# A change to a kernel

A Trainium2 kernel in raw Bass. Each change is traced through the code before it is run; then its result is given, and at the end why.

## The inputs

From the reference program:

~~~python
D_MODEL = 1024
BATCH = 1
SEQ = 512
DEPTH = 1
CTX_LEN = 256
GRID_W = 64
EPS = 1e-6
HEAD_DIM = 64
ROPE_THETA = 10000.0
ATT_HEADS = 8
ATT_KV_HEADS = 2
ATT_GROUP = ATT_HEADS // ATT_KV_HEADS
WINDOW = 128
ATT_BLOCK = 128
ATT_Q_W = ATT_HEADS * HEAD_DIM
ATT_KV_W = ATT_KV_HEADS * HEAD_DIM
SSM_HEADS = 8
SSM_HEAD_DIM = 64
SSM_INNER = SSM_HEADS * SSM_HEAD_DIM
SSM_GROUPS = 2
SSM_STATE = 64
SSM_CONV = 3
SSM_CHUNK = 128
SSM_BC_W = SSM_GROUPS * SSM_STATE
SSM_XBC_W = SSM_INNER + 2 * SSM_BC_W
DT_MIN = 0.001
DT_MAX = 0.1
FNET_GROUPS = 8
FNET_GROUP_DIM = 64
FNET_WIDTH = FNET_GROUPS * FNET_GROUP_DIM
SCONV_WIDTH = 512
SCONV_K = 3
N_BRANCHES = 4
BRANCH_W = 512
IN_SIZES = (ATT_Q_W, ATT_KV_W, ATT_KV_W, SSM_INNER, SSM_XBC_W, 2 * SSM_HEADS, FNET_WIDTH, 3 * SCONV_WIDTH)
IN_PROJ_W = sum(IN_SIZES)
N_EXPERTS = 32
N_EXPERT_GROUPS = 8
EXPERTS_PER_GROUP = N_EXPERTS // N_EXPERT_GROUPS
TOP_K = 2
D_EXPERT = 512
EXPERT_BLOCK = 128
~~~

The reference program's inputs, by name, type and shape:

~~~text
x: float32 [1, 512, 1024]
c: float32 [1, 1024]
ctx: float32 [1, 256, 1024]
c_ctx: float32 [1024]
norm1_w: float32 [1, 1024]
norm2_w: float32 [1, 1024]
w_ada: float32 [1, 1024, 6144]
b_ada: float32 [1, 6144]
w_in: float32 [1, 1024, 4112]
attn_sink: float32 [1, 8]
ssm_conv_w: float32 [1, 3, 768]
ssm_conv_b: float32 [1, 768]
ssm_dt_bias: float32 [1, 2, 8]
ssm_a_log: float32 [1, 2, 8]
ssm_d: float32 [1, 8]
ssm_norm_w: float32 [1, 512]
sconv_w: float32 [1, 3, 512]
w_gate: float32 [1, 1024, 4096]
b_gate: float32 [1, 4096]
w_branch: float32 [1, 4, 512, 1024]
w_o: float32 [1, 1024, 1024]
w_router: float32 [1024, 32]
router_bias: float32 [32]
moe_w1: float32 [1, 32, 1024, 512]
moe_w3: float32 [1, 32, 1024, 512]
moe_w2: float32 [1, 32, 512, 1024]
final_norm_w: float32 [1024]
~~~

## The kernel

This version passes the check below. Parts that the changes do not touch are left out, as marked.

~~~python
from contextlib import ExitStack
import numpy as np
import concourse.bass as bass
from concourse import mybir
F32 = mybir.dt.float32
FR = mybir.dt.float32r
I32 = mybir.dt.int32
U32 = mybir.dt.uint32
ALU = mybir.AluOpType
ACT = mybir.ActivationFunctionType
AX = mybir.AxisListType
P = 128
D, KD = 1024, 8
S, NCH = 512, 4
# ... lines 15 to 18 left out
NE, NG, EPG = 32, 8, 4
BLK = 128
SLOTS = 3
MAXH = 2 * S // (BLK // 2 + 1)
MAXU = SLOTS * MAXH
UNIT = 4096
# ... lines 25 to 27 left out
HALF = BLK // 2
NTAB = 2 * (MAXU + 6)
UM = 3 * NTAB
UM_N = UM + 5
EARLY = 2
E0 = NE // 2
VD = P + 16
NCOS = S // 2 + 1
C_ID, C_LE, C_GE, C_LT, C_GT, C_ONE, C_PERM, C_BD, C_MASK = 0, 128, 256, 384, 512, 640, 768, 896, 1152
# ... lines 37 to 41 left out
R_DTB, R_ALOG, R_D, R_SINK, R_RB, R_IE, R_IG, R_IB, R_IH = 0, 16, 32, 40, 48, 80, 112, 120, 248
R_N = 376
MIX_ORDER = (3, 2, 0, 1)
def timeline():
# ... lines 46 to 92 left out
    for i, n in enumerate(MIX_ORDER):
        if i == 3:
            t += [x for x in ssm if x]
            ssm = []
        for d in range(8):
# ... lines 98 to 104 stand in the diff
    if k in ("xbc", "xbcc"):
        return "xbc", s[1]
    if k in ("k", "kc"):
        return (k[0],)
# ... lines 109 to 134 left out
def bank_plan(steps):
    used, plan, rot = {}, {}, 0
    for s in steps:
# ... lines 138 to 141 left out
        elif k in ("gate", "proj", "O"):
# ... lines 143 to 147 left out
        elif k == "h2tr":
            b = 3 + s[1] % 2 * 2
        elif k in ("V", "T"):
            b = 5
        elif k in ("xtr", "btr", "F", "ytr"):
            b = 3 + s[1] % 2 * 4
        elif k in ("G", "y") and s[1] >= 2:
# ... lines 155 to 157 left out
        elif k == "ssq2" or s == ("mod", 0):
# ... lines 159 to 163 left out
        elif k in ("ynorm", "macc", "zk", "rtk", "dt"):
            continue
        elif k == "mr":
            b = 4 + s[1]
        elif k == "z":
            b = 3 + s[1]
        elif k == "rt":
# ... lines 171 to 180 stand in the diff
        plan[s] = (b, used[b])
        if k == "S" and len(head(2 * s[1])[3]) > 4:
            used[2] = used.get(2, 0) + 1
            plan["S5", s[1]] = (2, used[2])
# ... lines 185 to 197 left out
class Tally:
    def __init__(self, eng):
        self.eng, self.count, self.last = eng, {}, None
    def __call__(self, sem, value=None):
        n = self.count.get(sem.name, 0) + 1 if value is None else value
        self.count[sem.name] = n
        self.last = (sem, n)
        return sem, 1
# ... lines 206 to 209 left out
def build(nc, xT, ctxT, adaw, stream, consts, cossin, dft, cols, rows, wv, wrt, umap, wa, wb, w2, h2d, ybuf, gfin, out):
    ctx = ExitStack()
    BASE = 16512
    def at(name, off, shape, dt=F32):
        return nc.alloc_sbuf_tensor_at(name, shape, dt, offset=BASE + off)
# ... lines 215 to 267 left out
    CT = at("CT", 193728, [P, C_N])
# ... lines 269 to 272 left out
    RW = at("RW", o, [P, R_N]); o += up(R_N * 4)
    gf_at = [o]
    rsx = at("rsx", o, [P, S]); macc = [at("macc0", o, [P, S]), at("macc1", 170176, [P, S])]; mtmp = at("mtmp", o, [P, S]); o += up(2048)
    mods = at("mods", o, [P, 48, 2]); o += up(384)
# ... lines 277 to 290 left out
    ering = at("ering", 0, [P, SLOTS, 3, UNIT])
    sqs = at("sqs", 98304, [P, 4, S])
    hA = at("hA", 131072, [P, KD, S])
    h2t = at("h2t", 114688, [P, NCH, D])
    m0 = SLOTS * 3 * UNIT * 4
    dg = at("dg", 106496, [P, D])
    Xr = at("Xr", 177344, [P, KD, NCH, P])
    G2 = at("G2", 193728 + C_MASK * 4, [P, S])
    gfr = [at("gfr0", gf_at[0], [P, S]), at("gfr1", gf_at[1], [P, S])]
    WR = at("WR", m0, [P, KD, NE]); m0 += 1024
    um = at("um", m0, [P, UM_N]); m0 += up(UM_N * 4)
    ru = at("ru", m0, [P, 2]); m0 += 32
    vrow = at("vrow", m0, [P, 2, NTAB]); m0 += up(2 * NTAB * 4)
    swk = at("swk", m0, [P, KD, NE]); g16 = at("g16", m0, [P, 4, NCH, 16]); m0 += 1024
    swv = at("swv", m0, [P, NE]); m0 += 128
    rst = at("rst", m0, [P, 2, NCH]); m0 += 32
    lg = at("lg", m0, [P, NCH, NE]); m0 += 512
    both = at("both", m0, [P, 2, NCH, NE]); sel = at("sel", m0, [P, NCH, NE]); m0 += 512
    selm = at("selm", m0, [P, NCH, NE]); m0 += 512
    oh = at("oh", m0, [P, 2, NCH, NE]); m0 += 1024
    asg = at("asg", m0, [P, NCH, NE]); m0 += 512
    w32 = at("w32", m0, [P, NCH, NE]); m0 += 512
    w32b = at("w32b", m0, [P, NCH, NE]); m0 += 512
    g8 = at("g8", m0, [P, 6, NCH, 8]); m0 += 768
    sml = at("sml", m0, [P, 16, NCH]); m0 += 256
    cnt = at("cnt", m0, [P, 4, NE]); m0 += 512
    ucat = at("ucat", m0, [P, 4, 2 * NE]); m0 += 1024
    slotf = at("slotf", m0, [P, 2, NCH]); m0 += 32
    wts = at("wts", m0, [P, 2, NCH]); m0 += 32
    bex = at("bex", m0, [P, 2 * NE]); m0 += 256
# ... lines 321 to 327 stand in the diff
    tabt = at("tabt", m0, [P, NTAB], U32); m0 += up(NTAB * 4)
# ... lines 329 to 335 stand in the diff
    at_ = [at(f"at_{h}", m0 + 1024 * h, [P, S // 2]) for h in range(2)]; m0 += 2048
    assert m0 <= 177344, m0
    gat = at("gat", 0, [P, 2, NCH, D])
    fin = at("fin", 32768, [P, NCH, D])
    sq3 = at("sq3", 49152, [P, D])
    orow = at("orow", 53248, [P, NCH, D])
    rs3 = at("rs3", 69632, [P, 3, NCH])
    psum = ctx.enter_context(nc.psum_tensor("psum", [P, 8, 512], F32))
    def bk(b, n=1):
        return psum[:, b:b + n, :].rearrange("p b n -> p (b n)")
    steps = timeline()
    plan = bank_plan(steps)
    full = [ctx.enter_context(nc.semaphore(f"bank_full{i}")) for i in range(8)]
    empty = [ctx.enter_context(nc.semaphore(f"bank_read{i}")) for i in range(8)]
    def sem(name):
        return ctx.enter_context(nc.semaphore(name))
    x_in, c_in, const_in, cs_in, dft_in, small_in = map(sem, "x_in c_in const_in cs_in dft_in small_in".split())
    tile_in = [sem(f"tile_in{i}") for i in range(RING)]
    ada_tile = [sem(f"ada_tile{i}") for i in range(2)]
    ada_in = [sem(f"ada_in{i}") for i in range(4)]
    hi_ready, lo_ready, hhi_ready, hlo_ready, zk_done, mhi_ready, mlo_ready = map(
        sem, "hi_ready lo_ready hhi_ready hlo_ready zk_done mhi_ready mlo_ready".split())
    wv_in, macc_ready, sum_ready = sem("wv_in"), sem("macc_ready"), sem("sum_ready")
    x_again, wr_in, um_in = sem("x_again"), sem("wr_in"), sem("um_in")
    dve_c, act_c, pool_c = sem("dve_chain"), sem("act_chain"), sem("pool_chain")
    sq_ready, silu_e, sil_ready = map(sem, "sq_ready silu_e sil_ready".split())
    hm_ready, h_ready, padz = map(sem, "hm_ready h_ready padz".split())
    conv_done, tanh_done, xbc_ready, rope_ready = map(sem, "conv_done tanh_done xbc_ready rope_ready".split())
    dt_abs, dt_exp, dta_ready, ea_ready, wdd_ready, cds_ready = map(sem, "dt_abs dt_exp dta_ready ea_ready wdd_ready cds_ready".split())
    z_tanh, fodd_ready = sem("z_tanh"), sem("fodd_ready")
    smax_ready, exp_done, prob_ready = sem("smax_ready"), sem("exp_done"), sem("prob_ready")
    xdd_ready, am_ready, xd_ready = map(sem, "xdd_ready am_ready xd_ready".split())
    m_ready, gm_ready, y_done, ysq_done, ystd, ynorm_done = map(sem, "m_ready gm_ready y_done ysq_done ystd ynorm_done".split())
    bhi_ready, blo_ready = sem("bhi_ready"), sem("blo_ready")
    gate_done, merge_done = sem("gate_done"), sem("merge_done")
    xt_full, xs_ready, h_full, sig_ready, a1_done, act_ready = [
# ... lines 372 to 378 stand in the diff
    fin_ready, xrow_full, xrow_ready, gf_in, dg_ready, std3, out_ready, out_done, lg_ready, slot_ready = map(
        sem, "fin_ready xrow_full xrow_ready gf_in dg_ready std3 out_ready out_done lg_ready slot_ready".split())
    sq2_ready, ha_ready, sum2_ready, half_ready = map(sem, "sq2_ready ha_ready sum2_ready half_ready".split())
    sq7_ready, swk_ready, rst_ready = map(sem, "sq7_ready swk_ready rst_ready".split())
    rexp, asg_ready, pa_ready, bex_ready, oneb_ready, route_done = map(
        sem, "rexp asg_ready pa_ready bex_ready oneb_ready route_done".split())
# ... lines 385 to 392 left out
    for i_, s_ in enumerate(steps):
        x_ = tile_of(s_)
# ... lines 395 to 426 left out
    def job_full(eng, s):
        b, n = plan[s]
        eng.wait_ge(full[b], n)
    def job_read(eng, s):
        b, n = plan[s]
        eng.wait_ge(empty[b], n)
    def claim(eng, s):
        b, n = plan[s]
        if n > 1:
            eng.wait_ge(empty[b], n - 1)
        return b
# ... lines 438 to 443 left out
    def _(sp):
        sp.dma_start(QC[:, :], cols).then_inc(small_in, 16)
        sp.dma_start(RW[:, :], rows).then_inc(small_in, 16)
# ... lines 447 to 481 left out
        def early(u, k):
            sp.dma_start(ering[:, u, k, :], weights[k][E0 + u]).then_inc(w_in[u][k], 16)
        def chosen(j, k, e):
            sp.dma_start(ering[:, j, k, :], weights[k][bass.ds(e, 1), :, :].rearrange("a p n -> (a p) n")
                         ).then_inc(w_in[j][k], 16)
# ... lines 487 to 494 left out
        for c in range(NCH):
            job_read(sp, ("h2tr", c))
            sp.dma_start(h2d[c * P:(c + 1) * P, :], h2t[:, c, :]).then_inc(h2_out, 16)
        job_full(sp, ("bexp",))
        sp.wait_ge(route_done, 1)
        job_full(sp, ("g2",))
# ... lines 501 to 508 stand in the diff
        with sp.Fori(0, ROUNDS) as i:
            for j in range(SLOTS):
                u = i * SLOTS + j + SLOTS
                with sp.If(u < n):
                    e = sp.value_load(brow[0:1, bass.ds(u, 1)], min_val=0, max_val=NE - 1)
                    for k in range(3):
                        if k < 2:
                            sp.wait_ge(w13_free, i * SLOTS + j + 1)
                        else:
                            sp.wait_ge(y_full[0], i * SLOTS + j + 1)
                        chosen(j, k, e)
        nh = sp.value_load(nbk[0:1, 0:1], min_val=0, max_val=MAXU)
        for h, last in enumerate((n, nh)):
            sp.wait_ge(y_out[h], last * 16 + 16)
            sp.sem_inc(rows_home, 1)
# ... lines 524 to 531 left out
    def _(pe):
        def mm(out, lhsT, rhs, start, stop):
            return nc.tensor.matmul(out, lhsT, rhs, start=start, stop=stop)
        ID = CT[:, C_ID:C_ID + P]
        def three(out, w_hi, w_lo, h_hi, h_lo, start, stop):
# ... lines 537 to 542 stand in the diff
                o = (4 * u + j) * 2
                ins = mm(bk(0)[:, o:o + 2], modrow[:, u, j * P:j * P + P], QC[:, Q_SUM:Q_SUM + 2], True, True)
            return ins
        def split_there(x):
            pe.wait_ge(hi_ready, split_index[x] + 1)
            pe.wait_ge(lo_ready, split_index[x] + 1)
        def project(s, cols, x, ctx_side):
            b = claim(pe, s)
# ... lines 551 to 555 left out
            return ins.then_inc(full[b], 1)
        for s in steps:
            k0 = s[0]
            if k0 in ("ssq", "ssqc"):
                if k0 == "ssq":
                    pe.wait_ge(const_in, 16)
                b = claim(pe, s)
                pe.wait_ge(sum_ready, 1 if k0 == "ssq" else 2)
                if k0 == "ssq":
                    ins = mm(bk(b), CT[:, C_ONE:C_ONE + P], sq[:, 0, :], True, True)
                else:
                    for i in range(2):
                        ins = mm(bk(b)[:, 0:SC], CT[:, C_ONE:C_ONE + P], sq[:, KD, i * SC:i * SC + SC], i == 0, i == 1)
                ins.then_inc(full[b], 1)
            elif k0 == "mod" and s[1]:
                b = claim(pe, s)
                pe.wait_ge(macc_ready, 4 * s[1])
                for j in range(4):
                    ins = mm(bk(b)[:, 2 * j:2 * j + 2], macc[s[1] % 2][:, j * P:j * P + P], CT[:, C_ONE:C_ONE + 2], True, True)
                ins.then_inc(full[b], 1)
            elif k0 == "mr":
                b = claim(pe, s)
# ... lines 578 to 587 left out
                ins.then_inc(full[b], 1)
            elif k0 == "mod":
                to_columns(3).then_inc(full[0], 1)
# ... lines 591 to 600 left out
            elif k0 in ("v", "vc"):
# ... lines 602 to 608 left out
                ins.then_inc(full[b], 1)
            elif k0 == "zk":
                split_there(s)
                hi, lo = hi_place(s), lo_place(s)
                for c in range(NCH):
# ... lines 614 to 618 left out
                    if s[1] == 3:
                        ins.then_inc(full[b], 1)
                if s[1] < 3:
                    ins.then_inc(zk_done, 1)
            elif k0 == "rot":
                b = claim(pe, s)
                job_read(pe, ("k",) if s[1] == 0 else ("q", s[1] - 1))
                mm(bk(b), CT[:, C_PERM:C_PERM + P], ropet[:, s[1] % 2, :], True, True).then_inc(full[b], 1)
            elif k0 == "dec":
# ... lines 628 to 634 left out
                ins.then_inc(full[b], 1)
            elif k0 == "xtr":
# ... lines 637 to 641 left out
                ins.then_inc(full[b], 1)
            elif k0 == "btr":
# ... lines 644 to 647 left out
                ins.then_inc(full[b], 1)
            elif k0 == "V":
# ... lines 650 to 657 left out
                ins.then_inc(full[b], 1)
            elif k0 == "F":
# ... lines 660 to 667 left out
                ins.then_inc(full[b], 1)
            elif k0 == "st":
# ... lines 670 to 678 left out
                ins.then_inc(full[b], 1)
            elif k0 == "G":
# ... lines 681 to 683 left out
                mm(bk(b)[:, 0:P], xbcT[g * 64:g * 64 + 64, 4, o:o + P], xbcT[g * 64:g * 64 + 64, 5, o:o + P],
                   True, True).then_inc(full[b], 1)
            elif k0 == "seg":
# ... lines 687 to 690 left out
                mm(bk(b), CT[:, m:m + P], Am[:, d, :], True, True).then_inc(full[b], 1)
            elif k0 == "yoff":
# ... lines 693 to 699 left out
                ins.then_inc(full[b], 1)
            elif k0 == "y":
# ... lines 702 to 709 left out
                ins.then_inc(full[b], 1)
            elif k0 == "ytr":
# ... lines 712 to 716 left out
                ins.then_inc(full[b], 1)
            elif k0 == "S":
# ... lines 719 to 724 left out
                for i, c in enumerate(keys):
# ... lines 726 to 733 left out
                    if i == 3:
                        ins.then_inc(full[plan[s][0]], 1)
                    if i == 4:
                        ins.then_inc(full[plan["S5", p][0]], 1)
            elif k0 == "T":
# ... lines 739 to 745 left out
                ins.then_inc(full[b], 1)
            elif k0 == "O":
# ... lines 748 to 757 left out
                ins.then_inc(full[b], 1)
# ... lines 759 to 761 left out
            elif k0 == "proj":
# ... lines 763 to 782 left out
                ins.then_inc(full[b], 1)
            elif k0 == "wo":
# ... lines 785 to 794 left out
                ins.then_inc(full[b], 1)
            elif k0 == "ssq2":
# ... lines 797 to 799 left out
                for c in range(NCH):
                    for q in (0, KD - 1):
                        ins = mm(bk(b)[:, 2 * c:2 * c + 2], sqs[:, sq_tile(q), c * P:c * P + P], CT[:, C_ONE:C_ONE + 2], q == 0, q > 0)
                ins.then_inc(full[b], 1)
            elif k0 == "sw":
                b = claim(pe, s)
                pe.wait_ge(swk_ready, 1)
                for k in range(KD):
                    ins = mm(bk(b)[:, 0:NE], CT[:, C_ONE:C_ONE + P], swk[:, k, :], k == 0, k == KD - 1)
                ins.then_inc(full[b], 1)
            elif k0 == "rtk":
                k = s[1]
                b = claim(pe, ("rt",)) if k == 0 else plan[("rt",)][0]
# ... lines 813 to 816 left out
                for c in range(NCH):
                    ins = mm(bk(4 + c)[:, 0:NE], hA[:, k, c * P:c * P + P], WR[:, k, :], k == 0, k == KD - 1)
                if k == KD - 1:
                    ins.then_inc(full[b], 1)
            elif k0 == "h2tr":
                b = claim(pe, s)
                c = s[1]
                if c == 0:
                    job_read(pe, ("rt",))
                for k in range(KD):
                    ins = nc.tensor.transpose(bk(b, 2)[:, k * P:k * P + P], hA[:, k, c * P:c * P + P], ID)
                ins.then_inc(full[b], 1)
            elif k0 == "g2":
                b = claim(pe, s)
                pe.wait_ge(dg_ready, 1)
                for q in range(2):
                    ins = mm(bk(b)[q * HALF:q * HALF + HALF, :], CT[:, C_ONE:C_ONE + HALF], dg[:, q * S:q * S + S], True, True)
                ins.then_inc(full[b], 1)
            elif k0 == "cnt":
                b = claim(pe, s)
                pe.wait_ge(asg_ready, 1)
                ones = CT[:, C_ONE:C_ONE + P]
                rank = bk(b)[:, NE:NE + NCH * NE]
                mm(rank, CT[:, C_LT:C_LT + P], asg[:, :, :].rearrange("p c n -> p (c n)"), True, False)
# ... lines 841 to 846 stand in the diff
                mm(bk(b)[0:1, 0:P], bec[:, 0:1], ID, True, True).then_inc(full[b], 1)
            elif k0 == "tab":
                b = claim(pe, s)
                for i in range(8):
# ... lines 851 to 905 stand in the diff
                        with pe.If(i < nh):
                            up_and_gate(1, j, i + 1, here)
# ... lines 908 to 915 stand in the diff
                    down(0, j, u + 1, here)
        for c in range(NCH):
            b = 2 + c % 2 * 2
            if c >= 2:
                pe.wait_ge(xrow_ready, c - 1)
            for k in range(KD):
                ins = nc.tensor.transpose(bk(b, 2)[:, k * P:k * P + P], H[:, k, c * P:c * P + P], ID)
            ins.then_inc(xrow_full, 1)
    @block.scalar
    def _(act):
# ... lines 926 to 930 left out
        A(ea[:, :], RW[:, R_ALOG:R_ALOG + 16], ACT.Exp).then_inc(*t(ea_ready))
# ... lines 932 to 944 left out
        for s in steps:
# ... lines 946 to 949 left out
            if k0 in ("ssq", "ssqc"):
# ... lines 951 to 953 left out
                A(out[:, :], bk(b)[:, 0:n], ACT.Sqrt, scale=1.0 / D, bias=QC[:, Q_EPS:Q_EPS + 1]).then_inc(*t(empty[b], plan[s][1]))
# ... lines 955 to 958 left out
            elif s == ("mod", 0):
                for w, dst in enumerate((Hx, hcx)):
                    for k in range(KD):
                        act.wait_ge(hm_ready, w * KD + k + 1)
                        A(dst[:, k, :], dst[:, k, :], ACT.Identity, bias=mods[:, k, w:w + 1]).then_inc(*t(h_ready))
# ... lines 964 to 1121 left out
            elif k0 == "ssq2":
                b, _n = plan[s]
                job_full(act, s)
                A(rst[:, 0, :], bk(b)[:, 0:8].rearrange("p (c t) -> p c t", t=2)[:, :, 0], ACT.Sqrt, scale=1.0 / D,
                  bias=QC[:, Q_EPS:Q_EPS + 1]).then_inc(*t(empty[b], plan[s][1]))
            elif k0 == "h2tr":
# ... lines 1128 to 1130 left out
                A(h2t[:, s[1], :], bk(b, 2), ACT.Copy, scale=rst[:, 1, s[1]:s[1] + 1]).then_inc(*t(empty[b], plan[s][1]))
            elif k0 == "g2":
                b, _n = plan[s]
                job_full(act, s)
                A(G2[:, :], bk(b), ACT.Copy).then_inc(*t(empty[b], plan[s][1]))
            elif k0 == "rt":
# ... lines 1137 to 1139 left out
            elif k0 == "tab":
                act.wait_ge(oneb_ready, 1)
                for i in range(8):
                    A(oneb[:, i, :], oneb[:, i, :], ACT.Copy, scale=QC[:, Q_DST + i:Q_DST + i + 1]).then_inc(*t(tab_ready))
        HB, AT, YB = [bk(2), bk(3)], [bk(4), bk(5)], [bk(6), bk(7)]
        def sigma(h, count):
            act.wait_ge(h_full[h], count)
            A(sg[h][:, :], HB[h][:, 0:S // 2], ACT.Sigmoid).then_inc(sig_ready[h], 1)
        def act_columns(h, count):
            act.wait_ge(at_full[h], count)
            A(at_[h][:, :], AT[h][:, 0:S // 2], ACT.Copy).then_inc(at_ready[h], 1)
        sigma(0, 1)
# ... lines 1152 to 1163 stand in the diff
                with act.If(u + 1 < n):
                    sigma(0, u + 2)
        for c in range(NCH):
            act.wait_ge(xrow_full, c + 1)
            A(Xr[:, :, c, :], bk(2 + c % 2 * 2, 2).rearrange("p (k n) -> p k n", k=KD), ACT.Copy).then_inc(xrow_ready, 1)
        A(sqw[:, :], QC[:, Q_EPS:Q_EPS + 1], ACT.Sqrt).then_inc(*t(act_c))
        for c in range(NCH):
# ... lines 1171 to 1174 left out
            A(rs3[:, 1, c:c + 1], rs3[:, 0, c:c + 1], ACT.Sqrt, scale=1.0 / D, bias=QC[:, Q_EPS:Q_EPS + 1]).then_inc(*t(std3))
    @block.vector
    def _(v):
        t = Tally(v)
        V_ = nc.vector
        def link(ins):
            ins.then_inc(*t(dve_c))
            t.settle()
        def TT(out, a, b, op):
            return V_.tensor_tensor(out, a, b, op)
# ... lines 1185 to 1206 left out
                                    ALU.mult).then_inc(*t(xbc_ready))
        def norm_probs(h):
            W = len(head(h)[3]) * P
            v.wait_ge(exp_done, 2 * h + 2)
# ... lines 1211 to 1216 stand in the diff
            v.wait_ge(sq_ready, first + 1)
            for k in range(first + 1, last):
                v.wait_ge(sq_ready, k + 1)
                ins = TT(sq[:, first, :], sq[:, first, :], sq[:, k, :], ALU.add)
# ... lines 1221 to 1224 left out
        for s in steps:
# ... lines 1226 to 1230 left out
            if k0 in ("ssq", "ssqc", "ssq2"):
                job_read(v, s)
                if k0 == "ssq2":
# ... lines 1234 to 1240 left out
            elif k0 == "sw":
                v.wait_ge(wr_in, 16)
                link(V_.memset(pa[:, 0, :], 0.0))
                link(V_.memset(pa[:, 0, E0:E0 + EARLY], -float(HALF) / P))
                link(V_.memset(ucat[:, 3, :], 0.0))
                link(V_.memset(ucat[:, 3, NE:NE + 1], float(EARLY)))
                TT(dg[:, :].rearrange("p (k n) -> p k n", k=KD), CT[:, C_ID:C_ID + P].unsqueeze(1).to_broadcast([P, KD, P]),
                   hb(mods[:, 40:48, 0], P), ALU.mult).then_inc(*t(dg_ready))
                TT(swk[:, :, :], WR[:, :, :], hb(mods[:, 24:32, 0], NE), ALU.mult).then_inc(*t(swk_ready))
                job_full(v, s)
                V_.tensor_copy(swv[:, :], bk(b)[:, 0:NE]).then_inc(*t(empty[b], plan[s][1]))
            elif s == ("mod", 0):
                job_full(v, s)
                TT(mods[:, 0:16, :], bk(b)[:, 0:32].rearrange("p (j w) -> p j w", w=2),
# ... lines 1255 to 1426 left out
            elif k0 == "seg":
# ... lines 1428 to 1431 left out
                TT(e3, e3, Gm[:, d, :].unsqueeze(1).to_broadcast([P, 4, P]), ALU.mult).then_inc(*t(m_ready))
            elif k0 == "yoff":
# ... lines 1434 to 1437 left out
                TT(y4, bk(b).rearrange("p (d h n) -> p d h n", d=2, h=4),
                   e4.unsqueeze(3).to_broadcast([P, 2, 4, HD]), ALU.mult).then_inc(*t(empty[b], plan[s][1]))
# ... lines 1440 to 1501 left out
            elif k0 == "rt":
# ... lines 1503 to 1511 left out
                link(TT(sel[:, :, :], lg[:, :, :], RW[:, R_RB:R_RB + NE].unsqueeze(1).to_broadcast([P, NCH, NE]), ALU.add))
# ... lines 1513 to 1522 left out
                def first_max(out, x, iota, tmp, sm):
                    n = x.shape[2]
                    link(V_.tensor_reduce(sm, x, AX.X, ALU.max))
                    link(TT(tmp, x, sm.unsqueeze(2).to_broadcast([P, NCH, n]), ALU.is_equal))
                    link(V_.scalar_tensor_tensor(tmp, tmp, -1000.0, iota.unsqueeze(1).to_broadcast([P, NCH, n]),
                                                 ALU.mult, ALU.add))
                    link(V_.tensor_reduce(sm, tmp, AX.X, ALU.min))
                    link(TT(out, tmp, sm.unsqueeze(2).to_broadcast([P, NCH, n]), ALU.is_equal))
                first_max(g8[:, 3], g8[:, 0], RW[:, R_IG:R_IG + 8], g8[:, 1], sml[:, 0])
# ... lines 1532 to 1534 left out
                def flat(x):
                    return x.rearrange("p c g -> p (c g)").unsqueeze(2).to_broadcast([P, NCH * 8, 4])
                link(TT(m4, s4, flat(g8[:, 3]), ALU.mult))
                link(TT(m4, m4, flat(g8[:, 4]), ALU.add))
                first_max(oh[:, 0], selm[:, :, :], RW[:, R_IE:R_IE + NE], w32[:, :, :], sml[:, 1])
                link(V_.scalar_tensor_tensor(selm[:, :, :], oh[:, 0], -1.0e31, selm[:, :, :], ALU.mult, ALU.add))
                first_max(oh[:, 1], selm[:, :, :], RW[:, R_IE:R_IE + NE], w32[:, :, :], sml[:, 1])
                TT(asg[:, :, :], oh[:, 0], oh[:, 1], ALU.add).then_inc(*t(asg_ready))
                t.settle()
                for c in range(NCH):
                    t.settle()
# ... lines 1546 to 1551 stand in the diff
                link(V_.tensor_scalar(hv, C[:, 0, :], float(HALF), None, ALU.is_gt))
                for q in range(1, S // BLK):
                    link(V_.scalar_tensor_tensor(hv, C[:, 0, :], float(q * BLK + HALF), hv, ALU.is_gt, ALU.add))
                link(V_.tensor_scalar(C[:, 1, :], hv, float(BLK), None, ALU.mult))
                link(TT(lt, C[:, 0, :], C[:, 1, :], ALU.is_gt))
# ... lines 1557 to 1562 left out
                link(V_.tensor_scalar(bex[:, :], ucat[:, 1, :], ru[:, 0:1], None, ALU.is_le))
                V_.tensor_reduce(bec[:, 0:1], bex[:, :], AX.X, ALU.add).then_inc(*t(bex_ready))
                link(TT(ucat[:, 2, :], ucat[:, 1, :], ucat[:, 0, :], ALU.subtract))
                hs, ls = ucat[:, 2, 0:NE], ucat[:, 2, NE:2 * NE]
                link(TT(C[:, 2, :], ls, hs, ALU.subtract))
# ... lines 1568 to 1578 stand in the diff
                link(TT(w32b[:, :, cols_], w32b[:, :, cols_], sdt[:, :, :], ALU.subtract))
                V_.scalar_tensor_tensor(w32b[:, :, :], w32b[:, :, :], float(BLK), rk, ALU.mult, ALU.add).then_inc(*t(empty[b], plan[s][1]))
                job_read(v, s)
                job_full(v, ("bexp",))
                link(V_.tensor_copy(brow[0:1, :], bk(plan[("bexp",)][0])[0:1, 0:P]))
# ... lines 1584 to 1586 left out
                link(V_.tensor_scalar(sde[0:1, 2:3], nh_[0:1, :], 1.0, float(SLOTS), ALU.max, ALU.mult))
                TT(nbk[0:1, 1:2], sde[0:1, 2:3], n_, ALU.max).then_inc(*t(route_done))
                def over_experts(x):
                    link(TT(both[:, :, :, :], oh[:, :, :, :], x.unsqueeze(1).to_broadcast([P, 2, NCH, NE]), ALU.mult))
                    return both[:, :, :, :].rearrange("p k c n -> p (k c) n")
                link(V_.tensor_reduce(slotf[:, :, :].rearrange("p k c -> p (k c)"), over_experts(w32b[:, :, :]), AX.X, ALU.add))
                sf = slotf[:, :, :].rearrange("p k c -> p (k c)")
                link(V_.tensor_copy(bpi[:, 0], sf))
                link(V_.tensor_scalar(bpi[:, 1], bpi[:, 0], HALF.bit_length() - 1, None, ALU.arith_shift_right))
                link(V_.tensor_copy(bpf[:, 1], bpi[:, 1]))
# ... lines 1597 to 1602 stand in the diff
                link(TT(vrow[:, 0], vrow[:, 0], vrow[:, 1], ALU.subtract))
                TT(oneb[:, :, :], vrow[:, 0].unsqueeze(1).to_broadcast([P, 8, NTAB]),
                   hb(bpf[:, 1], NTAB), ALU.is_equal).then_inc(*t(oneb_ready))
                link(V_.tensor_reduce(wts[:, :, :].rearrange("p k c -> p (k c)"), over_experts(lg[:, :, :]), AX.X, ALU.add))
                link(TT(sml[:, 2], wts[:, 0, :], wts[:, 1, :], ALU.add))
                link(V_.reciprocal(sml[:, 2], sml[:, 2]))
# ... lines 1609 to 1654 stand in the diff
        def rows_sum(c):
            v.wait_ge(gat_in[c], 16)
            v.wait_ge(xrow_ready, c + 1)
            f = fin[:, c, :].rearrange("p (k n) -> p k n", k=KD)
# ... lines 1659 to 1662 left out
        def rows_norm(c):
# ... lines 1664 to 1667 left out
            for q in range(2):
                o = slice(q * S, q * S + S)
# ... lines 1670 to 1677 left out
    def _(g_):
        t = Tally(g_)
        G_ = nc.gpsimd
        def hb(ap, n):
            return ap.unsqueeze(2).to_broadcast([P, ap.shape[1], n])
        seg_i = 0
        for s in steps:
            k0 = s[0]
            t.settle()
            if k0 == "st":
                d, k = s[1:]
                c = st_chunk[d][k]
                if s == ("st", 0, 0):
                    g_.wait_ge(wdd_ready, 1)
                    job_read(g_, ("z", 3))
# ... lines 1693 to 1698 left out
            elif k0 == "seg":
                c, g, d = s[1:]
                if (c, g) == (0, 0):
                    job_full(g_, ("F", 3))
                    g_.wait_ge(rope_ready, 5)
# ... lines 1704 to 1709 left out
                if g == 0:
                    if c:
                        job_full(g_, ("y", c - 1, 1))
# ... lines 1713 to 1715 left out
        g_.wait_ge(merge_done, 32)
        for h in range(2):
            G_.memset(xr[h][:, :], 0.0).then_inc(*t(xr_zero))
# ... lines 1719 to 1721 left out
        def gather_at(h, at_rows):
            g_.sem_inc(idx_used, 1)
            G_.indirect_dma_start(out=xr[h][:, :], out_offset=None, in_=token_half,
                                  in_offset=bass.IndirectOffsetOnAxis(ap=at_rows, axis=0),
                                  bounds_check=2 * S - 1, oob_is_err=False).then_inc(xr_in[h], 16)
        def gather(h, col, count):
            G_.tensor_copy(idx[:, h:h + 1], tabt[:, col]).then_inc(idx_ready[h], 1)
            g_.wait_ge(idx_ready[h], count - 1)
            gather_at(h, idx[:, h:h + 1])
        def scatter(h, rows_):
            g_.sem_inc(idx_used, 1)
            G_.indirect_dma_start(out=row_half, in_=rows_[:, :], in_offset=None,
                                  out_offset=bass.IndirectOffsetOnAxis(ap=idx[:, 2 + h:3 + h], axis=0),
                                  bounds_check=4 * S - 1, oob_is_err=False).then_inc(y_out[h], 16)
        def rows_home_at(h, col, count):
            g_.wait_ge(y_read[h], count)
            G_.tensor_copy(idx[:, 2 + h:3 + h], tabd[:, col]).then_inc(idx_ready[2 + h], 1)
            g_.wait_ge(idx_ready[2 + h], count)
            scatter(h, ysb[h])
        for h in range(2):
            G_.tensor_copy(idx[:, 2 + h:3 + h], QC[:, Q_DUMP:Q_DUMP + 1]).then_inc(idx_ready[2 + h], 1)
            g_.wait_ge(idx_ready[2 + h], 1)
            scatter(h, xr[h])
        for h in range(2):
            g_.wait_ge(y_out[h], 16)
# ... lines 1747 to 1774 stand in the diff
    ctx.close()
def constants():
    p, f = np.arange(P)[:, None], np.arange(P)[None, :]
    perm = np.zeros((P, P))
# ... lines 1779 to 1803 left out
def kernel(**inputs):
# ... lines 1805 to 1813 left out
    w_in = a["w_in"][0]
# ... lines 1815 to 1838 left out
        elif kind in ("bg", "cg", "sx"):
# ... lines 1840 to 1861 left out
        _np.zeros((P, 1), _np.float32), _np.arange(P, dtype=_np.float32)[:, None],
# ... lines 1863 to 1868 left out
        _np.arange(BLK, dtype=_np.float32), (_np.arange(BLK) % HALF).astype(_np.float32)])
# ... lines 1870 to 1873 left out
    ins = {"xT": xT, "ctxT": ctxT, "adaw": ada[:4], "stream": stream, "consts": consts, "cossin": cossin, "dft": dft, "cols": cols,
           "rows": rows, "wv": _np.concatenate([chan(v, KD), chan(dt, KD)], axis=2), "wrt": chan(a["w_router"], KD), "umap": umap, "wa": w13[:, 0], "wb": w13[:, 1], "w2": w2,
           "gfin": _np.broadcast_to(a["final_norm_w"][None, :], (P, D))}
    ins = {"in_" + k: _np.ascontiguousarray(v) for k, v in ins.items()}
# ... lines 1878 to 1886 left out
~~~

## The check

Each version is built for the chip and then run in the instruction-level simulator with its race detector on. The run must end, and the outputs must be finite and agree with the reference within bounds. A version can fail by a data race, a semaphore race, a deadlock, NaN or inf, wrong values, a read of memory that it has not written, or a refusal by the build. The simulator fills memory that was never written with NaN and refuses most reads of bytes that still belong to an earlier tile.

## Change 1, to the kernel above

~~~diff
--- before.py
+++ after.py
@@ -98,7 +98,8 @@
             t += [("gate", n, d)] + side() + side() + [("proj", n, d)] + side() + side()
     for d in range(8):
         t += [("wo", d)] + ([("sw",)] if d == 1 else []) + ([("rtk", d - 2)] if d > 1 else [])
-    t += [("rtk", 6), ("ssq2",), ("rtk", 7), ("rt",)] + [("h2tr", c) for c in range(NCH)] + [("g2",), ("cnt",), ("bexp",), ("tab",)]
+    t += [("rtk", 6), ("ssq2",), ("rtk", 7), ("rt",)] + [("h2tr", c) for c in range(NCH)] + [("g2",), ("cnt",), ("pick", 0), ("bexp",), ("pick", 1),
+                                                                   ("up0",), ("tab",)]
     return t
 def tile_of(s):
     k = s[0]
@@ -171,10 +172,12 @@
             b = 7
         elif k == "g2":
             b = 3
-        elif k == "cnt":
-            b = 2
-        elif k == "tab":
-            b = 2
+        elif k == "pick":
+            b = s[1]
+        elif k == "bexp":
+            b = 5
+        elif k == "up0":
+            continue
         else:
             b = 7
         used[b] = used.get(b, 0) + 1
@@ -321,7 +324,8 @@
     bec = at("bec", m0, [P, 2]); m0 += 32
     brow = at("brow", m0, [1, P], I32); m0 += 512
     nbk = at("nbk", m0, [1, 2], I32); m0 += 32
-    sde = at("sde", m0, [P, 4]); sdt = at("sdt", m0 + 32, [P, NCH, EARLY]); m0 += 64
+    sde = at("sde", m0, [P, 4]); sv = at("sv", m0 + 64, [P, NCH, EARLY]); m0 += 32
+    sdt = at("sdt", m0 + 32, [P, NCH, EARLY]); m0 += 64
     bpf = at("bpf", m0, [P, 4, 8]); m0 += 128
     bpi = at("bpi", m0, [P, 2, 8], I32); m0 += 64
     tabd = at("tabd", m0, [P, NTAB], U32); m0 += up(NTAB * 4)
@@ -329,7 +333,8 @@
     idx = at("idx", m0, [P, 4], U32); m0 += 32
     xr = [at(f"xr{h}", m0 + 2048 * h, [P, S]) for h in range(2)]; m0 += 4096
     pa = at("pa", m0, [P, NCH + 1, NE])
-    onep = at("onep", m0 + 2048, [P, 8, BLK]); oneb = at("oneb", m0 + 6144, [P, 8, NTAB])
+    ohs = at("ohs", 131072, [P, NCH, EARLY * HALF])
+    onep = at("onep", 131072 + 2048, [P, 8, BLK]); oneb = at("oneb", 131072 + 6144, [P, 8, NTAB])
     xs_ = [at(f"xs_{h}", m0 + 2048 * h, [P, S]) for h in range(2)]; m0 += 4096
     ysb = [at(f"ysb{h}", m0 + 2048 * h, [P, S]) for h in range(2)]; m0 += 4096
     sg = [at(f"sg{h}", m0 + 1024 * h, [P, S // 2]) for h in range(2)]; m0 += 2048
@@ -372,7 +377,7 @@
         [sem(f"{name}{h}") for h in range(2)] for name in "xt_full xs_ready h_full sig_ready a1_done act_ready".split()]
     at_full, at_ready, y_full, y_read, y_out, xr_in = [
         [sem(f"{name}{h}") for h in range(2)] for name in "at_full at_ready y_full y_read y_out xr_in".split()]
-    w13_free, xr_zero, idx_used, gathers_out, rows_home = map(sem, "w13_free xr_zero idx_used gathers_out rows_home".split())
+    w13_free, xr_zero, idx_used, ohs_ready, rows_home = map(sem, "w13_free xr_zero idx_used ohs_ready rows_home".split())
     idx_ready = [sem(f"idx_ready{q}") for q in range(4)]
     w_in = [[sem(f"w_in{j}_{k}") for k in range(3)] for j in range(SLOTS)]
     gat_in, h2_out, tab_ready = [sem(f"gat_in{c}") for c in range(NCH)], sem("h2_out"), sem("tab_ready")
@@ -501,8 +506,9 @@
         e = sp.value_load(brow[0:1, EARLY:EARLY + 1], min_val=0, max_val=NE - 1)
         chosen(EARLY, 0, e)
         sp.wait_ge(h2_out, 16 * NCH)
-        sp.wait_ge(gathers_out, 1)
+        job_full(sp, ("pick", 1))
         chosen(EARLY, 1, e)
+        job_full(sp, ("tab",))
         chosen(EARLY, 2, e)
         sp.wait_ge(route_done, 3)
         n = sp.value_load(nbk[0:1, 1:2], min_val=1, max_val=MAXU)
@@ -537,6 +543,41 @@
             mm(out, w_hi, h_hi, start, False)
             mm(out, w_hi, h_lo, False, False)
             return mm(out, w_lo, h_hi, False, stop)
+        XT, HB, AT, YB = [bk(0), bk(1)], [bk(2), bk(3)], [bk(4), bk(5)], [bk(6), bk(7)]
+        def tokens_in(h, count):
+            pe.wait_ge(xr_in[h], 16 * count)
+            for q in range(4):
+                ins = nc.tensor.transpose(XT[h][:, q * P:q * P + P], xr[h][:, q * P:q * P + P], ID)
+            ins.then_inc(xt_full[h], 1)
+        def up_and_gate(h, j, count, arrived_at, frees=False):
+            pe.wait_ge(xs_ready[h], count)
+            for k in range(KD):
+                if k % 4 == 0:
+                    pe.wait_ge(w_in[j][k // 4], arrived_at)
+                o = k % 4 * P + k // 4 * HALF
+                for c in range(2):
+                    w = (k % 4 * 2 + c) * S
+                    ins = mm(HB[h][c * HALF:c * HALF + HALF, :], xs_[h][:, o:o + HALF], ering[:, j, k // 4, w:w + S],
+                             k == 0, k == KD - 1)
+                    if frees and k + c == 0:
+                        ins.then_inc(w13_free, 1)
+            ins.then_inc(h_full[h], 1)
+        def act_turn(h, count):
+            pe.wait_ge(act_ready[h], count)
+            for q in range(2):
+                ins = nc.tensor.transpose(AT[h][:, q * P:q * P + P], sg[h][:, q * P:q * P + P], ID)
+            ins.then_inc(at_full[h], 1)
+        def down(h, j, count, arrived_at):
+            pe.wait_ge(at_ready[h], count)
+            pe.wait_ge(y_read[h], count)
+            pe.wait_ge(w_in[j][2], arrived_at)
+            for f in range(4):
+                o = f % 2 * P + f // 2 * HALF
+                for c in range(2):
+                    w = f * D + c * S
+                    ins = mm(YB[h][c * HALF:c * HALF + HALF, :], at_[h][:, o:o + HALF], ering[:, j, 2, w:w + S],
+                             f == 0, f == 3)
+            ins.then_inc(y_full[h], 1)
         def to_columns(u):
             job_read(pe, ("mr", u))
             for j in range(4):
@@ -841,6 +882,18 @@
                 pe.wait_ge(pa_ready, 1)
                 mm(rank, ones, pa[:, 0:NCH, :].rearrange("p c n -> p (c n)"), False, True)
                 mm(bk(b)[:, 0:NE], ones, pa[:, NCH, :], True, True).then_inc(full[b], 1)
+            elif k0 == "pick":
+                b = claim(pe, s)
+                pe.wait_ge(ohs_ready, 1)
+                for k in range(4):
+                    o = (s[1] * 4 + k) * P
+                    for c in range(NCH):
+                        if k == 0:
+                            job_read(pe, ("h2tr", c))
+                        ins = mm(bk(b)[:, k * P:k * P + P], h2t[:, c, o:o + P], ohs[:, c, :], c == 0, c == NCH - 1)
+                ins.then_inc(full[b], 1)
+            elif k0 == "up0":
+                up_and_gate(0, 0, 1, 16)
             elif k0 == "bexp":
                 b = claim(pe, s)
                 pe.wait_ge(bex_ready, 1)
@@ -851,55 +904,20 @@
                     pe.wait_ge(tab_ready, i + 1)
                     ins = mm(bk(b)[:, 0:NTAB], onep[:, i, :], oneb[:, i, :], i == 0, i == 7)
                 ins.then_inc(full[b], 1)
-        XT, HB, AT, YB = [bk(0), bk(1)], [bk(2), bk(3)], [bk(4), bk(5)], [bk(6), bk(7)]
-        def tokens_in(h, count):
-            pe.wait_ge(xr_in[h], 16 * count)
-            for q in range(4):
-                ins = nc.tensor.transpose(XT[h][:, q * P:q * P + P], xr[h][:, q * P:q * P + P], ID)
-            ins.then_inc(xt_full[h], 1)
-        def up_and_gate(h, j, count, arrived_at):
-            pe.wait_ge(xs_ready[h], count)
-            for k in range(KD):
-                if k % 4 == 0:
-                    pe.wait_ge(w_in[j][k // 4], arrived_at)
-                o = k % 4 * P + k // 4 * HALF
-                for c in range(2):
-                    w = (k % 4 * 2 + c) * S
-                    ins = mm(HB[h][c * HALF:c * HALF + HALF, :], xs_[h][:, o:o + HALF], ering[:, j, k // 4, w:w + S],
-                             k == 0, k == KD - 1)
-            ins.then_inc(h_full[h], 1)
-        def act_turn(h, count):
-            pe.wait_ge(act_ready[h], count)
-            for q in range(2):
-                ins = nc.tensor.transpose(AT[h][:, q * P:q * P + P], sg[h][:, q * P:q * P + P], ID)
-            ins.then_inc(at_full[h], 1)
-        def down(h, j, count, arrived_at):
-            pe.wait_ge(at_ready[h], count)
-            pe.wait_ge(y_read[h], count)
-            pe.wait_ge(w_in[j][2], arrived_at)
-            for f in range(4):
-                o = f % 2 * P + f // 2 * HALF
-                for c in range(2):
-                    w = f * D + c * S
-                    ins = mm(YB[h][c * HALF:c * HALF + HALF, :], at_[h][:, o:o + HALF], ering[:, j, 2, w:w + S],
-                             f == 0, f == 3)
-                    if h == 0 and f + c == 0:
-                        ins.then_inc(w13_free, 1)
-            ins.then_inc(y_full[h], 1)
         job_read(pe, ("g2",))
-        for c in range(NCH):
-            job_read(pe, ("h2tr", c))
         pe.wait_ge(route_done, 3)
-        tokens_in(0, 1)
-        up_and_gate(0, 0, 1, 16)
-        tokens_in(1, 1)
-        tokens_in(0, 2)
         nh = pe.value_load(nbk[0:1, 0:1], min_val=0, max_val=MAXU)
         n = pe.value_load(nbk[0:1, 1:2], min_val=1, max_val=MAXU)
+        act_turn(0, 1)
+        up_and_gate(0, 1, 2, 16, True)
+        tokens_in(0, 1)
+        tokens_in(1, 1)
+        down(0, 0, 1, 16)
+        pe.wait_ge(slot_ready, 1)
         with pe.Fori(0, ROUNDS) as i:
-            for j in range(SLOTS):
-                u = i * SLOTS + j
-                here, then = i * 16 + 16, i * 16 + 16 + 16 * (j == SLOTS - 1)
+            for q in range(SLOTS):
+                u, j = i * SLOTS + q + 1, (q + 1) % SLOTS
+                here, then = i * 16 + 16 * (1 + (q == 2)), i * 16 + 16 * (1 + (q > 0))
                 with pe.If(u < n):
                     act_turn(0, u + 1)
                     if j == SLOTS - 1:
@@ -908,8 +926,8 @@
                             tokens_in(1, i + 2)
                             act_turn(1, i + 1)
                     with pe.If(u + 1 < n):
-                        up_and_gate(0, (j + 1) % SLOTS, u + 2, then)
-                        tokens_in(0, u + 3)
+                        up_and_gate(0, (j + 1) % SLOTS, u + 2, then, True)
+                        tokens_in(0, u + 1)
                     if j == SLOTS - 1:
                         with pe.If(i < nh):
                             down(1, j, i + 1, here)
@@ -1152,12 +1170,14 @@
         act.wait_ge(route_done, 3)
         nh = act.value_load(nbk[0:1, 0:1], min_val=0, max_val=MAXU)
         n = act.value_load(nbk[0:1, 1:2], min_val=1, max_val=MAXU)
+        act_columns(0, 1)
+        sigma(0, 2)
         with act.Fori(0, ROUNDS) as i:
-            for j in range(SLOTS):
-                u = i * SLOTS + j
+            for q in range(SLOTS):
+                u = i * SLOTS + q + 1
                 with act.If(u < n):
                     act_columns(0, u + 1)
-                    if j == SLOTS - 1:
+                    if q == 1:
                         with act.If(i < nh):
                             sigma(1, i + 1)
                             act_columns(1, i + 1)
@@ -1211,6 +1231,26 @@
             link(TT(amx[:, h, 4:5], amx[:, h, 2:3], amx[:, h, 3:4], ALU.add))
             link(V_.reciprocal(amx[:, h, 5:6], amx[:, h, 4:5]))
             V_.tensor_scalar(sc[:, h % 3, 0:W], sc[:, h % 3, 0:W], amx[:, h, 5:6], None, ALU.mult).then_inc(*t(prob_ready))
+        XT, HB, YB = [bk(0), bk(1)], [bk(2), bk(3)], [bk(6), bk(7)]
+        def token_columns(h, count):
+            v.wait_ge(xt_full[h], count)
+            TT(xs_[h][:, :].rearrange("p (q a n) -> p q a n", q=4, a=2), XT[h].rearrange("p (q a n) -> p q a n", q=4, a=2),
+               mods[:, 24:32, 0].rearrange("p (a q) -> p q a", q=4).unsqueeze(3).to_broadcast([P, 4, 2, HALF]),
+               ALU.add).then_inc(xs_ready[h], 1)
+        def first_tokens(s_):
+            TT(xs_[0][:, :].rearrange("p (q a n) -> p q a n", q=4, a=2),
+               bk(0, 2).rearrange("p (a q m) -> p q a m", a=2, q=4)[:, :, :, s_ * HALF:s_ * HALF + HALF],
+               mods[:, 24:32, 0].rearrange("p (a q) -> p q a", q=4).unsqueeze(3).to_broadcast([P, 4, 2, HALF]),
+               ALU.add).then_inc(xs_ready[0], 1)
+        def silu_times(h, count):
+            v.wait_ge(sig_ready[h], count)
+            TT(sg[h][:, :], sg[h][:, :], HB[h][:, 0:S // 2], ALU.mult).then_inc(a1_done[h], 1)
+            v.wait_ge(a1_done[h], count)
+            TT(sg[h][:, :], sg[h][:, :], HB[h][:, S // 2:S], ALU.mult).then_inc(act_ready[h], 1)
+        def rows_out(h, count, full_at):
+            v.wait_ge(y_full[h], full_at)
+            v.wait_ge(y_out[h], 16 * count)
+            TT(ysb[h][:, :], YB[h], G2[:, :], ALU.mult).then_inc(y_read[h], 1)
         def hb(ap, n):
             return ap.unsqueeze(2).to_broadcast([P, ap.shape[1], n])
         for first, last in ((0, KD), (KD, KD + NCH)):
@@ -1546,6 +1586,12 @@
                     TT(pa[:, c + 1, :], pa[:, c, :], asg[:, c, :], ALU.add).then_inc(*t(dve_c if c < NCH - 1 else pa_ready))
             elif k0 == "cnt":
                 job_full(v, s)
+                rk = bk(b)[:, NE:NE + NCH * NE].rearrange("p (c n) -> p c n", n=NE)
+                cols_ = slice(E0, E0 + EARLY)
+                link(V_.scalar_tensor_tensor(sv[:, :, :], rk[:, :, cols_], float(HALF + 1), asg[:, :, cols_], ALU.add, ALU.mult))
+                TT(ohs[:, :, :].rearrange("p c (s n) -> p c s n", s=EARLY),
+                   RW[:, R_IB + 1:R_IB + 1 + HALF].unsqueeze(1).unsqueeze(1).to_broadcast([P, NCH, EARLY, HALF]),
+                   sv[:, :, :].unsqueeze(3).to_broadcast([P, NCH, EARLY, HALF]), ALU.is_equal).then_inc(*t(ohs_ready))
                 C = cnt
                 link(V_.tensor_copy(C[:, 0, :], bk(b)[:, 0:NE]))
                 hv, lt = ucat[:, 0, 0:NE], ucat[:, 0, NE:2 * NE]
@@ -1568,11 +1614,9 @@
                 link(TT(C[:, 2, :], C[:, 2, :], hv, ALU.subtract))
                 def each(x):
                     return x.unsqueeze(1).to_broadcast([P, NCH, NE])
-                rk = bk(b)[:, NE:NE + NCH * NE].rearrange("p (c n) -> p c n", n=NE)
                 link(TT(w32b[:, :, :], rk, each(C[:, 1, :]), ALU.is_ge))
                 link(TT(w32b[:, :, :], w32b[:, :, :], each(C[:, 2, :]), ALU.mult))
                 link(TT(w32b[:, :, :], w32b[:, :, :], each(hs), ALU.add))
-                cols_ = slice(E0, E0 + EARLY)
                 link(V_.scalar_tensor_tensor(sde[:, 0:EARLY], hs[:, cols_], nh_, um[:, UM + 3:UM + 5], ALU.subtract, ALU.subtract))
                 link(V_.scalar_tensor_tensor(sdt[:, :, :], rk[:, :, cols_], 0.0, sde[:, 0:EARLY].unsqueeze(1).to_broadcast([P, NCH, EARLY]),
                                              ALU.is_lt, ALU.mult))
@@ -1597,6 +1641,9 @@
                 link(V_.scalar_tensor_tensor(bpf[:, 0], bpf[:, 1], -float(HALF), sf, ALU.mult, ALU.add))
                 link(TT(onep[:, :, :], RW[:, R_IH:R_IH + BLK].unsqueeze(1).to_broadcast([P, 8, BLK]), hb(bpf[:, 0], BLK),
                         ALU.is_equal))
+                for q in range(2):
+                    job_full(v, ("pick", q))
+                first_tokens(0)
                 link(V_.tensor_scalar(ru[:, 1:2], nh_, 2.0, None, ALU.mult))
                 link(V_.scalar_tensor_tensor(vrow[:, 0], um[:, 0:NTAB], ru[:, 1:2], RW[:, R_IB:R_IB + NTAB], ALU.add, ALU.max))
                 link(V_.scalar_tensor_tensor(vrow[:, 1], um[:, NTAB:2 * NTAB], nh_, um[:, 2 * NTAB:UM], ALU.is_le, ALU.mult))
@@ -1609,46 +1656,34 @@
                 for k in range(2):
                     link(TT(wts[:, k, :], wts[:, k, :], sml[:, 2], ALU.mult))
             elif k0 == "tab":
+                silu_times(0, 1)
+                v.wait_ge(h_full[0], 1)
+                first_tokens(1)
                 job_full(v, s)
                 link(V_.tensor_scalar(tabd[:, :], bk(b)[:, 0:NTAB], QC[:, Q_DUMP:Q_DUMP + 1], None, ALU.add))
                 V_.tensor_scalar(tabt[:, :], tabd[:, :], 4 * S + 2 * S - 1, None, ALU.bitwise_and).then_inc(*t(slot_ready))
-        XT, HB, YB = [bk(0), bk(1)], [bk(2), bk(3)], [bk(6), bk(7)]
-        def token_columns(h, count):
-            v.wait_ge(xt_full[h], count)
-            TT(xs_[h][:, :].rearrange("p (q a n) -> p q a n", q=4, a=2), XT[h].rearrange("p (q a n) -> p q a n", q=4, a=2),
-               mods[:, 24:32, 0].rearrange("p (a q) -> p q a", q=4).unsqueeze(3).to_broadcast([P, 4, 2, HALF]),
-               ALU.add).then_inc(xs_ready[h], 1)
-        def silu_times(h, count):
-            v.wait_ge(sig_ready[h], count)
-            TT(sg[h][:, :], sg[h][:, :], HB[h][:, 0:S // 2], ALU.mult).then_inc(a1_done[h], 1)
-            v.wait_ge(a1_done[h], count)
-            TT(sg[h][:, :], sg[h][:, :], HB[h][:, S // 2:S], ALU.mult).then_inc(act_ready[h], 1)
-        def rows_out(h, count, full_at):
-            v.wait_ge(y_full[h], full_at)
-            v.wait_ge(y_out[h], 16 * count)
-            TT(ysb[h][:, :], YB[h], G2[:, :], ALU.mult).then_inc(y_read[h], 1)
         for h in range(2):
             v.sem_inc(y_read[h], 1)
         job_read(v, ("g2",))
-        token_columns(0, 1)
-        silu_times(0, 1)
-        token_columns(1, 1)
-        token_columns(0, 2)
         v.wait_ge(route_done, 3)
         nh = v.value_load(nbk[0:1, 0:1], min_val=0, max_val=MAXU)
         n = v.value_load(nbk[0:1, 1:2], min_val=1, max_val=MAXU)
+        silu_times(0, 2)
+        token_columns(0, 1)
+        token_columns(1, 1)
+        rows_out(0, 1, 1)
         with v.Fori(0, ROUNDS) as i:
-            for j in range(SLOTS):
-                u = i * SLOTS + j
-                if j == SLOTS - 1:
+            for q in range(SLOTS):
+                u = i * SLOTS + q + 1
+                if q == 1:
                     with v.If(i < nh):
                         silu_times(1, i + 1)
                         token_columns(1, i + 2)
                 with v.If(u < n):
                     with v.If(u + 1 < n):
                         silu_times(0, u + 2)
-                        token_columns(0, u + 3)
-                    if j == SLOTS - 1:
+                        token_columns(0, u + 1)
+                    if q == 1:
                         with v.If(i < nh):
                             rows_out(1, i + 1, i + 1)
                     rows_out(0, u + 1, u + 1)
@@ -1747,28 +1782,26 @@
         g_.wait_ge(slot_ready, 1)
         g_.wait_ge(h2_out, 16 * NCH)
         for h in range(2):
-            gather_at(h, tabt[:, h * (2 * SLOTS - 1):h * (2 * SLOTS - 1) + 1])
-        g_.sem_inc(gathers_out, 1)
+            gather_at(h, tabt[:, 2 * EARLY + h:2 * EARLY + h + 1])
         for h in range(2):
             g_.wait_ge(xt_full[h], 1)
-            gather(h, (slice(2, 3), slice(4 * SLOTS - 1, 4 * SLOTS))[h], 2)
-        g_.wait_ge(xt_full[0], 2)
-        gather(0, slice(4, 5), 3)
+            gather(h, (slice(2 * SLOTS, 2 * SLOTS + 1), slice(4 * SLOTS - 1, 4 * SLOTS))[h], 2)
         g_.wait_ge(route_done, 3)
         nh = g_.value_load(nbk[0:1, 0:1], min_val=0, max_val=MAXU)
         n = g_.value_load(nbk[0:1, 1:2], min_val=1, max_val=MAXU)
+        rows_home_at(0, slice(0, 1), 2)
         with g_.Fori(0, ROUNDS) as i:
-            for j in range(SLOTS):
-                u = i * SLOTS + j
+            for q in range(SLOTS):
+                u = i * SLOTS + q + 1
                 with g_.If(u < n):
-                    if j == SLOTS - 1:
+                    if q == 1:
                         with g_.If(i < nh):
                             g_.wait_ge(xt_full[1], i + 2)
                             gather(1, bass.ds(i * (2 * SLOTS) + 6 * SLOTS - 1, 1), i + 3)
                     with g_.If(u + 1 < n):
-                        g_.wait_ge(xt_full[0], u + 3)
-                        gather(0, bass.ds(u * 2 + 6, 1), u + 4)
-                    if j == SLOTS - 1:
+                        g_.wait_ge(xt_full[0], u + 1)
+                        gather(0, bass.ds(u * 2 + 6, 1), u + 2)
+                    if q == 1:
                         with g_.If(i < nh):
                             rows_home_at(1, bass.ds(i * (2 * SLOTS) + 2 * SLOTS - 1, 1), i + 2)
                     rows_home_at(0, bass.ds(u * 2, 1), u + 2)
~~~

### Trace

1. Hunks in order.
 - Timeline: `cnt, pick 0, bexp, pick 1, up0, tab` follow `g2`.
 - Banks: pick takes 0 and 1, bexp 5, cnt and tab fall to the default 7, up0 has no plan.
 - SBUF: `sv` is new; `ohs`, `onep`, `oneb` sit at 131072.
 - Semaphores: `ohs_ready` replaces `gathers_out`.
 - SP: new gates for `chosen(EARLY,1)` and `(EARLY,2)`.
 - PE: helpers moved, `w13_free` moved into `up_and_gate`, loop rotated by one unit.
 - ACT, DVE, Pool: the same rotation; DVE gains `first_tokens`; Pool gathers start at unit 2.

2. Space. MAXH = 1024//65 = 15, MAXU = 45, NTAB = 102, UM_N = 311. With `up` taken as 32-byte rounding, from 147456: WR 148480, um 149728, ru 149760, vrow 150592, swk 151616, swv 151744, rst 151776, lg 152288, sel/selm 153312, oh 154336, asg 154848, w32 and w32b 155872, g8 156640, sml 156896, cnt 157408, ucat 158432, slotf and wts 158496, bex 158752, bec 158784, brow 159296, nbk 159328, the sde group (+96) 159424, bpf 159552, bpi 159616, tabd and tabt 160448, idx 160480, xr 164576, xs_ 168672, ysb 172768, sg 174816, at_ 176864. The assert allows 177344, so 480 bytes remain.

3. Does `sv` collide? With m the old m0, `sv` is at m+64 to m+96. `sdt` is now (m+32)+32 = m+64, the same bytes. `sv` is read by the `ohs` operation; `sdt` is written much later on the same in-order DVE, with `link` waits between. The value of `sv` is dead by then, so the alias does no harm. bpf starts at m+96.

4. New home of ohs/onep/oneb: ohs 131072 to 133120, onep to 137216, oneb (3264 bytes) to 140480, all inside hA (131072 to 147456). The hA readers printed are rtk and h2tr, both on PE before cnt. DVE writes ohs after `job_full(v, s)` for cnt, and matmuls complete in program order, so hA is dead. The region is also ering slot 2, part 2: its load waits `job_full(sp, ("tab",))`, after PE's last read of ohs, onep and oneb. Slot 2, part 1 covers h2t (114688 to 131072): its load waits 64 on `h2_out` and pick 1 full. Pick 0 precedes pick 1 on PE. Both loads are covered.

5. xs_[0] at 164576 shares bytes with `pa`. PE reads pa in cnt, and DVE's first_tokens(0) comes after cnt full. Closed.

6. Bank 7: rt, cnt, tab. cnt claims after rt was read. DVE reads the rank until the w32b operation increments `empty[b]`, and tab's claim waits for that. bexp on bank 5 claims after h2tr 3 was read. It never increments empty, but no planned job follows there; AT[1] is first written inside the PE loop, after `pe.wait_ge(slot_ready, 1)`, later than brow's copy. YB[1] in bank 7 is covered by the same wait against the tab read.

7. up0 writes bank 2 with no claim. Who read bank 2 last? The wo and gate lines are left out. up0 waits `xs_ready[0]`, which DVE raises after cnt, itself after the whole of hA was made from the merged outputs. The chain orders it as far as the printed lines show. Picks do claim banks 0 and 1; the plans of their earlier jobs are partly left out.

8. Pick arithmetic. `pa[:,0]` puts -64/128 in each partition, so the ones matmul gives rk = rank - 64 for experts 16 and 17. sv = (rk + 65)*asg = rank + 1, or 0 if unassigned. The iota slice holds 1 to 64, so slot = rank for the first 64 tokens and nothing else matches. This agrees with bpf[:,0] = rk mod 64. The matmul h2t[token, feature] by ohs[token, (s n)] gives feature by slot. Column (a*4+k)*128 + s*64 + n is what `(a q m)` with its slice reads, and xs_ column q*128 + a*64 + n matches `o = k % 4 * P + k // 4 * HALF`. Each group of four chunks closes before the next `start` in its bank, so clearing the bits loses nothing.

9. Operand rules: sv reads one PSUM tensor and asg from SBUF; first_tokens reads one PSUM tensor and mods. Picks take both operands from SBUF and write 512 fp32 per bank. All are legal.

10. Cycle among pick, tab and sigma? DVE order: ohs, bex, bexp copy, onep, both picks full, first_tokens(0), oneb. PE order: pick 0 (ohs), bexp, pick 1, up0 (xs_ready 1, weights asked for early), tab (tab_ready). ACT scales oneb, then runs sigma(0,1) on h_full 1. DVE's tab step waits sig_ready 1, h_full 1, then tab. No engine waits for something behind itself. first_tokens(1) overwrites xs_[0] only after h_full 1.

11. Prologue. PE: act_turn(0,1), up of unit 1 (act_ready 1 means bank 2 was read; xs_ready 2), tokens_in(0,1), tokens_in(1,1), down unit 0 (y_read initial 1). May tokens_in overwrite bank 0 while DVE reads it? The gather needs slot_ready, raised after first_tokens(1); closed. DVE: silu(0,2), then token_columns(0,1) over xs_[0], safe since sig_ready 2 follows h_full 2; xs_ready becomes 3. rows_out(0,1,1) takes y_read to 2. Pool's unit 0 scatter waits 2, and y_out becomes 32.

12. Loop, first trip (u=1, j=1): act_turn 2; up unit 2, slot 2, count 3, arrival 16; tokens_in(0,2) is unit 3, from column 6. Pool waits xt_full 2 and gathers column 8, unit 4, idx count 3. At q=1 (u=2, j=2), `here` is 16, the h=1 work runs on column 5, and `then` is 32 for unit 3. At q=2 (u=3, j=0), `here` is 32. Middle, i=4, q=1: u=14, slot 2, arrival 80, and `then` 96 for unit 15, slot 0. Last, n=45: u=44 at i=14, q=1, with no further up; u=45 fails u<n everywhere. The h=1 gather reaches column 14*6+17 = 101 < 102. With n at least 3*nh, every i<nh has its u<n.

13. `w13_free` now rises at the first matmul of the next unit's up. SP loading unit L waits for L-2, met by unit L-2's up, whose weights were loaded before L. For slot 2, the h=1 up stands before the next h=0 up, so it is covered. Part 2 waits y_full[0], and down(1) precedes down(0). Neither race nor deadlock appears.

14. Removed waits: h2tr reads are now waited in pick for all four chunks; `gathers_out` guarded h2t, now covered by pick 1 full. at_[0] is rewritten after at_full 2, which follows down unit 0; sg[0] after at_full 1. y_out ends at n*16+16, as SP expects.

15. Weighing: no fault was found. The riskiest new access is bank 7, shared by rank and table, closed by tab's claim on cnt's empty count; next is part 2 of slot 2 over onep, closed by `job_full(sp, ("tab",))`. What stays open is the unprinted history of banks 0 to 2 and the step loops' handling of new names. The forecast is a pass.

Verdict before the run: it passes the check (chance of passing: 82 in 100).

### Result

The version passed the check.

## Why change 1 passed

A near version deadlocked:

~~~text
DeadlockException: Deadlock detected!
simulate(): machine quiescent with 12 timeline(s) still parked — deadlock:
  The program has branches, so an instruction said to be still to come may never run.
  Core 0: PE is stuck at I-4523 (EventSemaphore, just before kernel.py:910): bank_read7 (Sem115) is 58 and must be >= 59. Everything found on this core that adds to it has run; DVE I-8226 (TensorScalarPtr, kernel.py:1624) is the last in program order.
[cut]
~~~

From that version to this one:

~~~diff
--- before.py
+++ after.py
@@ -906,5 +906,4 @@
                 ins.then_inc(full[b], 1)
         job_read(pe, ("g2",))
-        job_read(pe, ("tab",))
         pe.wait_ge(route_done, 3)
         nh = pe.value_load(nbk[0:1, 0:1], min_val=0, max_val=MAXU)
@@ -915,4 +914,5 @@
         tokens_in(1, 1)
         down(0, 0, 1, 16)
+        pe.wait_ge(slot_ready, 1)
         with pe.Fori(0, ROUNDS) as i:
             for q in range(SLOTS):
~~~

The easiest place to break is bank 7. `cnt` and `tab` both fall to the default bank. DVE reads the table there with `link(V_.tensor_scalar(tabd[:, :], bk(b)[:, 0:NTAB], ...))`, and PE later writes the same bank as `YB[1]`.

That read increments no `empty` semaphore, so the code gives `job_read` nothing to meet. The near version asked for it anyway with `job_read(pe, ("tab",))`. PE stopped with bank_read7 at 58, needing 59, and everything that adds to it had run. The 58 fits `claim`, which asks for one less than the job's own 59.

This version drops that wait and puts `pe.wait_ge(slot_ready, 1)` before the loop. `slot_ready` is raised by the `tabt` instruction. It follows the linked `tabd` instruction, which `link` settles first, so the bank-7 read is over. The brow copy from bank 5 is earlier on DVE, so `AT[1]` is covered too. Both banks are first rewritten inside the loop.

DVE reaches `slot_ready` after `silu_times(0, 1)`, `first_tokens(1)` and the table matmuls. PE issues `up0` and `tab` before its new wait, so no cycle forms. The rule that decides is in the code: a semaphore wait needs increments that reach its value. The PSUM page of the Trainium skill says why some wait is needed, since two engines may not touch one bank and quadrant together.

On a chip. No chip run of this version is shown, and a pass in the simulator leaves that open.

The trace in hindsight. The forecast was right. Step 6 decided it: it noted that rank, table and `YB[1]` share bank 7 and that the loop's first write comes after `pe.wait_ge(slot_ready, 1)`. Step 10 traced the order of PE, DVE and ACT up to the table and found no cycle. The trace did not remark that `tab` raises no `empty` count, which is what the near version tripped on.

One clause of step 14 is false: `gathers_out` did not guard h2t. Pool raised it once the gathers were issued, those gathers read `token_half` and write `xr`, and the SP wait on `h2_out` in the line above already covered the stores out of h2t. That wait stays, so the outcome does not change; pick 1 full is needed because the picks are new readers of h2t. The result settles in the simulator the doubts left open in steps 7 and 15, which rested on left-out lines: the earlier use of banks 0 to 2, and how the step loops handle the new names.

To carry over. When PSUM jobs are moved to other banks and a wait stands in for the reader's release, check that the awaited semaphore is really incremented after that read. Here the table's reader signals `slot_ready`, not the bank's `empty`.
